# A change to a kernel

A Trainium2 kernel in raw Bass. Each change is traced through the code before it is run; then its result is given, and at the end why.

## The inputs

From the reference program:

~~~python
D_MODEL = 1024
BATCH = 1
SEQ = 256
DEPTH = 2
HEAD_DIM = 64
NORM_EPS = 1e-6
NEG = -1e30
N_EVEN = (DEPTH + 1) // 2
N_ODD = DEPTH // 2
A_HEADS = 8
A_PATTERNS = ((128, 1), (512, 4), (2048, 16))
A_WIDTH = A_HEADS * HEAD_DIM
B_HEADS = 8
B_Q_LORA = D_MODEL // 4
B_KV_LORA = D_MODEL // 8
B_NOPE = HEAD_DIM
B_ROPE = HEAD_DIM // 2
B_V = HEAD_DIM
B_QBLOCK = 128
ROPE_THETA = 10000.0
B_WIDTH = B_HEADS * B_V
IN_E_WIDTH = 3 * A_WIDTH + B_Q_LORA + B_KV_LORA + B_ROPE
MIX_E_WIDTH = A_WIDTH + B_WIDTH
C_HEADS = D_MODEL // HEAD_DIM
C_WIDTH = C_HEADS * HEAD_DIM
GRID_W = 64
NA_ROWS = 8
NA_COLS = 16
NA_KEY_COLS = 2 * NA_COLS
D_FF = ((8 * D_MODEL // 3 + 255) // 256) * 256
N_EXPERTS = 8
TOP_K = 2
D_FF_EXPERT = 7 * D_MODEL // 2
kernel_name = "hybrid_dilated_mla_natten_moe_encoder"
_drawn_inputs = setup_inputs
def setup_inputs(seed: int = 0) -> dict:
    key = jax.random.key(seed)
    keys = iter(jax.random.split(key, 32))
    f32 = jnp.float32
    def normal(shape, fan_in):
        return jax.random.normal(next(keys), shape, f32) * (fan_in ** -0.5)
    def gain(shape):
        return 1.0 + 0.05 * jax.random.normal(next(keys), shape, f32)
    return {
        "x": jax.random.normal(next(keys), (BATCH, SEQ, D_MODEL), f32),
        "ln_mix_e": gain((N_EVEN, D_MODEL)),
        "w_in_e": normal((N_EVEN, D_MODEL, IN_E_WIDTH), D_MODEL),
        "mla_q_norm": gain((N_EVEN, B_Q_LORA)),
        "mla_w_uq": normal((N_EVEN, B_Q_LORA, B_HEADS * (B_NOPE + B_ROPE)), B_Q_LORA),
        "mla_kv_norm": gain((N_EVEN, B_KV_LORA)),
        "mla_w_ukv": normal((N_EVEN, B_KV_LORA, B_HEADS * (B_NOPE + B_V)), B_KV_LORA),
        "w_out_e": normal((N_EVEN, MIX_E_WIDTH, D_MODEL), MIX_E_WIDTH),
        "ln_ffn_e": gain((N_EVEN, D_MODEL)),
        "ffn_w_gate": normal((N_EVEN, D_MODEL, D_FF), D_MODEL),
        "ffn_w_up": normal((N_EVEN, D_MODEL, D_FF), D_MODEL),
        "ffn_w_down": normal((N_EVEN, D_FF, D_MODEL), D_FF),
        "ln_mix_o": gain((N_ODD, D_MODEL)),
        "na_w_qkv": normal((N_ODD, D_MODEL, 3 * C_WIDTH), D_MODEL),
        "na_rpb": 0.1 * jax.random.normal(next(keys), (N_ODD, C_HEADS, 2 * NA_ROWS - 1, 2 * NA_COLS - 1), f32),
        "na_w_out": normal((N_ODD, C_WIDTH, D_MODEL), C_WIDTH),
        "ln_ffn_o": gain((N_ODD, D_MODEL)),
        "moe_router": normal((N_ODD, D_MODEL, N_EXPERTS), D_MODEL),
        "moe_w_gate": normal((N_ODD, N_EXPERTS, D_MODEL, D_FF_EXPERT), D_MODEL),
        "moe_w_up": normal((N_ODD, N_EXPERTS, D_MODEL, D_FF_EXPERT), D_MODEL),
        "moe_w_down": normal((N_ODD, N_EXPERTS, D_FF_EXPERT, D_MODEL), D_FF_EXPERT),
        "ln_final": gain((D_MODEL,)),
    }
def setup_inputs(seed=0):
    import zlib
    import numpy as np
    out = dict(_drawn_inputs(seed))
    spreads = {}
    factors = {'mla_q_norm': 4.611,
     'mla_kv_norm': 3.174,
     'ln_mix_o': 4.27,
     'na_rpb': 3.966,
     'ln_ffn_o': 3.456}
    for name, (base, spread) in spreads.items():
        noise = np.random.default_rng([zlib.crc32(name.encode()), seed]).standard_normal(out[name].shape)
        drawn = base * np.exp(spread * noise) if base else spread * noise
        out[name] = __import__('jax').numpy.asarray(drawn.astype(out[name].dtype))
    for name, factor in factors.items():
        out[name] = (out[name] * factor).astype(out[name].dtype)
    return out
~~~

## The kernel

This version passes the check below. Parts that the changes do not touch are left out, as marked.

~~~python
from contextlib import ExitStack
import numpy as np
import concourse.bass as bass
from concourse import mybir
ALU = mybir.AluOpType
ACT = mybir.ActivationFunctionType
F32 = mybir.dt.float32
F32R = mybir.dt.float32r
BF16 = mybir.dt.bfloat16
I32 = mybir.dt.int32
U32 = mybir.dt.uint32
AX_X = mybir.AxisListType.X
P = 128
D = 1024
SEQ = 256
T = SEQ // P
KD = D // P
# ... lines 18 to 24 left out
BK = HD + ROPE
D_FF = 2816
E, EFF = 8, 3584
# ... lines 28 to 30 left out
UNIT = 2048
# ... lines 32 to 44 left out
X_TILES = {1: 0, 2: 4, 3: 8, 4: 12}
XN_ROWS = {"na": 2, 4: 4}
# ... lines 47 to 52 stand in the diff
C_ID, C_TRI, C_IOTA, C_ONES = 1152, 1280, 1408, 1664
C_TOK, C_FREE = 1792, 1800
C_ALL = 1802
def constants():
# ... lines 57 to 75 left out
    c[:, C_TRI:C_TRI + P] = np.triu(np.ones((P, P)), 1)
# ... lines 77 to 98 left out
def trunk(nc, x, ln_mix_e, w_in_e, mla_q_norm, mla_w_uq, mla_kv_norm, mla_w_ukv, w_out_e,
          ln_ffn_e, ffn_w_gate, ffn_w_up, ffn_w_down, ln_mix_o, na_w_qkv, na_rpb, na_w_out,
          ln_ffn_o, moe_router, moe_w_gate, moe_w_up, moe_w_down, ln_final, gain_cols, tables, out):
    with ExitStack() as ctx:
        def sb(name, shape, dt=F32):
            return ctx.enter_context(nc.sbuf_tensor(name, shape, dt))
        def sem(name):
            return ctx.enter_context(nc.semaphore(name))
        raw = sb("raw", [P, RING, UNIT])
        w_hi = sb("w_hi", [P, PARTS, UNIT], F32R)
        w_lo = sb("w_lo", [P, PARTS, UNIT], F32R)
        xres = sb("xres", [P, T, D])
        xn = sb("xn", [P, T, D])
        t_hi = sb("t_hi", [P, KD, SEQ], F32R)
        t_lo = sb("t_lo", [P, KD, SEQ], F32R)
        h_hi = sb("h_hi", [P, 2, HALF], F32R)
        h_lo = sb("h_lo", [P, 2, HALF], F32R)
        kc_rest = sb("kc_rest", [P, 2, D], F32R)
        gain_t = sb("gain_t", [P, 4, KD])
        r_row = sb("r_row", [P, SEQ])
        rq = sb("rq", [P, T])
        lat_gain = sb("lat_gain", [P, QL + KVL])
        router = sb("router", [P, KD, E])
# ... lines 122 to 127 stand in the diff
        qk_lo = sb("qk_lo", [P, 4096], F32R)
# ... lines 129 to 135 stand in the diff
        def heads_of(w, offset, n, k):
            return w[:, offset:offset + n].rearrange("p (m s) -> p m s", m=k)
# ... lines 138 to 145 left out
        lat_t = [[heads_of(w, 3072, 1024, 2)[:, h, :] for h in range(2)]
                 + [v.rearrange("p k s -> p (k s)")[:, 512 * h:512 * h + 512] for h in range(4)]
                 + [hid_w[:, h, :] for h in range(2)]
                 for w, v, hid_w in ((qk_hi, t_hi, h_hi), (qk_lo, t_lo, h_lo))]
# ... lines 150 to 172 left out
        vc = part_of(0, 2048).rearrange("p (t c) -> p t c", t=T)
        rpb = [part_of(o, 8 * RPB_RUN).rearrange("p (h f) -> p h f", h=8) for o in (2048, 7168)]
# ... lines 175 to 180 stand in the diff
        pick = qk_hi[:, 3072:3328].rearrange("p (t s) -> p t s", t=T)
        comb = qk_hi[:, 3328:3584]
        pick_c = part_of(4608, 256).rearrange("p (t s) -> p t s", t=T)
        r = part_of(4864, 256)
        logits = r[:, 0:16].rearrange("p (t e) -> p t e", t=T)
        top_v = r[:, 16:32].rearrange("p (t e) -> p t e", t=T)
        top_f = r[:, 32:48].rearrange("p (t e) -> p t e", t=T)
        one_ab = r[:, 48:80].rearrange("p (t c e) -> p t c e", t=T, c=2)
        gate = r[:, 80:96].rearrange("p (t e) -> p t e", t=T)
        mask = r[:, 96:112].rearrange("p (t e) -> p t e", t=T)
# ... lines 191 to 196 left out
        top_i = sb("top_i", [P, T, 8], U32)
# ... lines 198 to 200 left out
        row_i = sb("row_i", [P, 1], U32)
        sum_d = [nc.dram_tensor(f"moe_sum{i}", (SEQ + P, D), F32, kind="Internal").ap() for i in range(2)]
        y_tok = part_of(6400, 1024)
        token_in = tab[:, C_TOK:C_TOK + 4 * T].rearrange("p (t c) -> p t c", t=T)
        rs_next, rs_s = sb("rs_next", [P, 1]), sb("rs_s", [P, 1])
        free_row = sb("free_row", [P, 1])
        row_next, gate_next = sb("row_next", [P, 1], U32), sb("gate_next", [P, 1])
        row_s, gate_s = sb("row_s", [P, 1], U32), sb("gate_s", [P, 1])
        over = sb("over", [P, 1], I32)
# ... lines 210 to 225 left out
        lat_in, router_in, rpb_in = sem("lat_in"), sem("router_in"), sem("rpb_in")
        tab_b = sem("tab_b")
# ... lines 228 to 233 stand in the diff
        std_done, rstd_done, xn_ready = sem("std_done"), sem("rstd_done"), sem("xn_ready")
        t_mm, t_hi_done, t_lo_done = sem("t_mm"), sem("t_hi_done"), sem("t_lo_done")
# ... lines 236 to 246 left out
        h_hi_done, h_lo_done = sem("h_hi_done"), sem("h_lo_done")
        route_v, route_mm, route_a = sem("route_v"), sem("route_mm"), sem("route_a")
# ... lines 249 to 254 stand in the diff
        y_out, y_rest = sem("y_out"), sem("y_rest")
        scat_mm, y_add, gate_ready = sem("scat_mm"), sem("y_add"), sem("gate_ready")
        xn_hi_done, xn_lo_done = sem("xn_hi_done"), sem("xn_lo_done")
        route_step = sem("route_step")
# ... lines 259 to 276 left out
        def moe_sweep(eng, first, middle, edge, last, sweep, ahead=None):
            base = U_MOE + sweep * E * MOE_UNITS
            first(base, sweep)
            with eng.Fori(0, E - 1) as e:
                if ahead is not None:
# ... lines 282 to 292 left out
        def _(sp):
            def load(u, src):
# ... lines 295 to 297 left out
                dst = raw[:, u.raw, 0:k * n].rearrange("p (k n) -> p k n", k=k)
                sp.dma_start(dst, src).then_inc(raw_full[u.raw], 16)
            for t in range(T):
                sp.dma_start(xres[:, t, :], x[0, t * P:(t + 1) * P, :]).then_inc(x_in[t], 16)
            for half, full in enumerate((w0_full, raw_full[0])):
                dst = raw[:, 0, half * UNIT // 2:(half + 1) * UNIT // 2].rearrange("p (k n) -> p k n", k=KD // 2)
                sp.dma_start(dst, w_in[:, 4 * half:4 * half + 4, 3 * A_W:3 * A_W + QL]).then_inc(full, 16)
            for i, (c0, n) in list(enumerate(IN_COLS))[1:]:
# ... lines 306 to 322 left out
            def gate_up(e, j, base, c):
                cols = bass.ds(j * HALF, HALF)
                for i, w in enumerate((w_eg, w_eg, w_eu, w_eu)):
# ... lines 326 to 359 left out
        def _(act):
            act.dma_start(tab[:, C_ID:C_ID + P], tables[:, C_ID:C_ID + P]).then_inc(ident_in, 16)
            act.dma_start(gain_t[:], gain_cols.rearrange("p (n k) -> p n k", n=4)).then_inc(gain_in[0], 16)
# ... lines 363 to 407 left out
            for i in range(4):
                act.wait_ge(t_mm, i + 1)
                for k in (2 * i, 2 * i + 1):
                    last = act.activation(t_hi[:, k, :], banks[:, i, (k % 2) * SEQ:(k % 2 + 1) * SEQ], ACT.Copy,
                                          scale=gain_t[:, 0, k:k + 1])
# ... lines 413 to 419 left out
            act.dma_start(router[:], moe_router[0].rearrange("(k p) n -> p k n", p=P)).then_inc(router_in, 16)
# ... lines 421 to 461 left out
            act.copy(mask_b[:], tab[:, C_MASK:C_MASK + GRID_W]).then_inc(tab_b, 1)
# ... lines 463 to 488 left out
            def softmax(n, kind, h):
                b = n % 4
                act.wait_ge(max_ready, n + 1)
                for t in range(T):
                    src = (banks[:, S_BANK[b]] if kind == "latent" else prob[:, b])[:, t * SEQ:(t + 1) * SEQ]
                    last = act.activation(prob[:, b, t * SEQ:(t + 1) * SEQ], src, ACT.Exp,
                                          bias=neg_max[:, b, t:t + 1],
                                          scale=BK ** -0.5 if kind == "latent" else 1.0,
# ... lines 497 to 528 left out
            def ffn_act(j, jj):
# ... lines 530 to 532 left out
                act.copy(h_hi[:, jj, :], hid[:]).then_inc(h_hi_done, 1)
# ... lines 534 to 546 left out
            def qkv_out(i):
# ... lines 548 to 556 left out
                else:
                    act.wait_ge(rstd_done, 6)
                    for t in range(T):
                        last = act.activation(vc[:, t, 256 * (i - 8):256 * (i - 8) + 256], src[:, t, :], ACT.Copy,
                                              scale=rstd[:, t:t + 1])
# ... lines 562 to 590 left out
            for i in range(4):
                act.wait_ge(t_mm, 20 + i + 1)
                for k in (2 * i, 2 * i + 1):
                    last = act.activation(x_t[:, k, :], banks[:, i, (k % 2) * SEQ:(k % 2 + 1) * SEQ], ACT.Copy,
                                          scale=gain_t[:, 3, k:k + 1])
# ... lines 596 to 600 left out
            warm(ACT.Exp)
            act.wait_ge(route_v, 2)
# ... lines 603 to 621 stand in the diff
            def hid_t_hi(s, slot=0):
                act.wait_ge(ht_mm, s + 1)
# ... lines 624 to 627 left out
            def y_scaled(u, v, sweep):
# ... lines 629 to 631 left out
                for c in range(2):
                    act.activation(y_tok[:, c * HALF:(c + 1) * HALF], banks[:, c, :], ACT.Copy,
                                   scale=gate_s[:]).then_inc(y_free, 1)
# ... lines 635 to 663 left out
            def edge(e, base, sweep):
                v = e + sweep * E
                s = v * MOE_STEPS + (MOE_STEPS - 1)
                for c in (36, 37, 38, 39):
# ... lines 668 to 674 stand in the diff
                    hi(unit_of(base, e, c))
                act.wait_ge(rs_set, v + 2)
# ... lines 677 to 714 left out
        def _(dve):
# ... lines 716 to 719 left out
            def lo(u, n=UNIT):
                dve.wait_ge(hi_done, u.count())
                dve.tensor_tensor(w_lo[:, u.part, 0:n], raw[:, u.raw, 0:n],
                                  w_hi[:, u.part, 0:n].bitcast(F32), ALU.subtract).then_inc(lo_done, 1)
            def norm_apply(n, gain):
                for t in range(T):
                    col = slice(t, t + 1)
                    dve.wait_ge(ss_done, 8 + t + 1)
                    dve.tensor_scalar(mean_sq[:, col], sums_sq[:, col], 1.0 / D, EPS, ALU.mult,
                                      ALU.add).then_inc(ms_done, 1)
# ... lines 730 to 733 left out
                    dve.scalar_tensor_tensor(out=xn[:, t, :], in0=xres[:, t, :], scalar=rstd[:, col],
                                             in1=gain_rows[gain], op0=ALU.mult, op1=ALU.mult).then_inc(xn_ready, 1)
            def turned_lo(q, n, bank):
                for i in range(4):
                    dve.wait_ge(t_hi_done, 4 * q + i + 1)
                    for k in (2 * i, 2 * i + 1):
                        last = dve.scalar_tensor_tensor(
                            out=t_lo[:, k, :], in0=banks[:, bank + i, (k % 2) * SEQ:(k % 2 + 1) * SEQ],
                            scalar=gain_t[:, n, k:k + 1], in1=t_hi[:, k, :].bitcast(F32),
                            op0=ALU.mult, op1=ALU.subtract)
                    last.then_inc(t_lo_done, 1)
            def row_factors(n):
                dve.wait_ge(ss_done, 2 * n + 2)
                dve.tensor_scalar(mean_sq[:], sums_sq[:], 1.0 / D, EPS, ALU.mult, ALU.add).then_inc(ms_done, 2)
# ... lines 748 to 754 left out
            def split_t_lo(q):
                for i in range(4):
                    dve.wait_ge(t_hi_done, 4 * q + i + 1)
                    dve.tensor_tensor(t_lo[:, 2 * i:2 * i + 2, :],
                                      banks[:, i, :].rearrange("p (k s) -> p k s", k=2),
                                      t_hi[:, 2 * i:2 * i + 2, :].bitcast(F32), ALU.subtract).then_inc(t_lo_done, 1)
            dve.wait_ge(gain_in[0], 16)
            for i in range(4):
# ... lines 763 to 770 left out
                dve.tensor_tensor(w_lo[:, 0, cut], raw[:, 0, cut], w_hi[:, 0, cut].bitcast(F32),
                                  ALU.subtract).then_inc(w0_lo if i < 3 else lo_done, 1)
            dve.wait_ge(ss_done, 2)
            dve.tensor_scalar(mean_sq[:], sums_sq[:], 1.0 / D, EPS, ALU.mult, ALU.add).then_inc(ms_done, 2)
            dve.tensor_copy(ident_b[:], ident).then_inc(tab_b, 1)
# ... lines 776 to 784 left out
            def rest(dst, dst_hi, bank, n_out):
                dve.wait_ge(proj_out, n_out)
                dve.tensor_tensor(dst, banks[:, bank, :].rearrange("p (a b) -> p a b", a=2), dst_hi.bitcast(F32),
                                  ALU.subtract).then_inc(qk_rest, 1)
# ... lines 789 to 796 left out
            def in_rest(i):
                if i < 4:
                    rest_queries(qa_t, i - 2, 4 + i % 4, i + 1)
                else:
                    c = slice(2 * (i - 4), 2 * (i - 4) + 2)
                    dve.wait_ge(proj_out, i + 1)
                    dve.tensor_tensor(ka_t[1][:, c, :], k_tmp_a[:, i - 4], ka_t[0][:, c, :].bitcast(F32),
                                      ALU.subtract).then_inc(qk_rest, 1)
            def k_scale(i):
# ... lines 806 to 808 left out
                dve.tensor_tensor(k_tmp_a[:, i - 4], banks[:, 4 + i % 4, :].rearrange("p (a b) -> p a b", a=2), both,
                                  ALU.mult).then_inc(k_scaled, 1)
# ... lines 811 to 814 left out
            dve.tensor_scalar(lat_ms[:, 2:4], lat_ss[:, 2:4], 1.0 / KVL, EPS, ALU.mult, ALU.add).then_inc(lat_v, 1)
# ... lines 816 to 830 left out
            def rope(x1, x2, c, s, tmp, y1, y2, step):
# ... lines 832 to 834 left out
                dve.tensor_tensor(tmp(3), x2, c, ALU.mult).then_inc(lat_v, 1)
                dve.wait_ge(lat_v, step + 1)
                dve.tensor_tensor(y1, tmp(0), tmp(1), ALU.subtract)
                dve.tensor_tensor(y2, tmp(2), tmp(3), ALU.add).then_inc(lat_v, 1)
# ... lines 839 to 863 left out
            for h in range(BH):
                dve.wait_ge(lat_a, 6 + h)
                dve.tensor_tensor(lat_t[1][h][0:BK, :], banks[0:BK, h % 4, :], lat_t[0][h][0:BK, :].bitcast(F32),
                                  ALU.subtract).then_inc(lat_v, 1)
            def row_max(n, kind, h):
# ... lines 869 to 873 left out
                if kind == "latent":
# ... lines 875 to 877 left out
                    dve.tensor_scalar(neg_max[:, b, :], neg_max[:, b, :], BK ** -0.5, None,
                                      ALU.mult).then_inc(max_ready, 1)
# ... lines 880 to 902 left out
            def head_group(g, col):
# ... lines 904 to 907 left out
                for t in range(T):
                    dve.tensor_tensor(
# ... lines 910 to 912 left out
                        ALU.mult).then_inc(xn_ready if g % 2 else heads_out, 1)
# ... lines 914 to 921 left out
            def residual(bank, u):
                dve.wait_ge(used, u + 1)
                for t in range(T):
                    both = xres[:, t, :].rearrange("p (a b) -> p a b", a=2)
                    dve.tensor_tensor(both, both, banks[:, bank + 2 * t:bank + 2 * t + 2, :],
                                      ALU.add).then_inc(x_tile, 1)
            def residual_by_half(n, bank, u, factor=None):
                for c in range(2):
# ... lines 930 to 933 left out
                    for t in range(T):
                        cols = xres[:, t, c * HALF:(c + 1) * HALF]
                        out_half = banks[:, bank + 2 * t + c, :]
                        if factor is None:
                            dve.tensor_tensor(cols, cols, out_half, ALU.add).then_inc(x_tile, 1)
                        else:
                            dve.scalar_tensor_tensor(out=cols, in0=out_half, scalar=factor[:, t:t + 1], in1=cols,
                                                     op0=ALU.mult, op1=ALU.add).then_inc(x_tile, 1)
# ... lines 942 to 947 left out
            def ffn_dve(u_g, u_u, j, jj):
                dve.wait_ge(used, u_g.count())
                both = lambda w: w.rearrange("p (k s) -> p k s", k=2)
                dve.tensor_tensor(both(act_g), both(banks[:, 4 + 2 * jj, :]),
                                  r_row[:].unsqueeze(1).broadcast_to([P, 2, SEQ]), ALU.mult).then_inc(gate_scaled, 1)
                dve.wait_ge(silu_done, j + 1)
                dve.wait_ge(used, u_u.count())
                dve.tensor_tensor(hid[:], act_g[:], banks[:, 5 + 2 * jj, :], ALU.mult).then_inc(hid_done, 1)
                dve.wait_ge(h_hi_done, j + 1)
                dve.tensor_tensor(h_lo[:, jj, :], hid[:], h_hi[:, jj, :].bitcast(F32),
                                  ALU.subtract).then_inc(h_lo_done, 1)
# ... lines 959 to 972 left out
            def rest_keys(u):
                dve.wait_ge(proj_out, 12 + u + 1)
                dve.tensor_tensor(kc_t[1][u], k_tmp_c[:, u], kc_t[0][u].bitcast(F32), ALU.subtract).then_inc(qk_rest, 1)
            for i in range(8):
# ... lines 977 to 979 left out
                else:
                    dve.wait_ge(used, U_QKV + i + 1)
                    dve.wait_ge(row_out, 3)
                    dve.tensor_tensor(k_tmp_c[:, i - 4], banks[:, 4 + i % 4, :].rearrange("p (a b) -> p a b", a=2),
                                      r_row[:].unsqueeze(1).broadcast_to([P, 2, SEQ]), ALU.mult).then_inc(k_scaled, 1)
                if i >= 5:
                    rest_keys(i - 5)
# ... lines 987 to 992 stand in the diff
                row_max(n, "neighbourhood", n - 16)
                if n in (19, 21, 22):
# ... lines 995 to 1000 left out
            def x_lo(t):
                dve.wait_ge(xn_hi_done, t + 1)
                dve.tensor_tensor(xn_split[1][:, t, :], xres[:, t, :], xn_split[0][:, t, :].bitcast(F32),
                                  ALU.subtract).then_inc(xn_lo_done, 1)
            dve.wait_ge(x_tile, X_TILES[4])
            for t in range(T):
                dve.tensor_copy(xn_split[0][:, t, :], xres[:, t, :]).then_inc(xn_hi_done, 1)
            x_lo(0)
# ... lines 1009 to 1016 stand in the diff
            last.then_inc(route_step, 1)
            dve.wait_ge(route_step, 2)
            dve.wait_ge(std_done, 8)
            dve.reciprocal(rstd[:], std[:]).then_inc(rstd_done, 2)
            for t in range(T):
                dve.max_index(out=top_i[:, t, :], in_max=top_v[:, t, :], in_values=logits[:, t, :])
            dve.tensor_tensor(top_w[:, :, 0], top_v[:, :, 1], top_v[:, :, 0], ALU.subtract).then_inc(route_step, 1)
            dve.wait_ge(route_step, 3)
            dve.tensor_copy(top_f[:], top_i[:]).then_inc(route_step, 1)
            dve.wait_ge(route_step, 4)
            experts = tab[:, C_IOTA:C_IOTA + E].unsqueeze(1).unsqueeze(1).broadcast_to([P, T, 2, E])
# ... lines 1028 to 1038 stand in the diff
            dve.tensor_scalar(place[:], place[:], -1.0, None, ALU.add).then_inc(route_v, 1)
            dve.wait_ge(route_v, 3)
            for t in range(T):
                last = dve.tensor_scalar(pick[:, t, :], tab[:, C_IOTA:C_IOTA + P], place[:, t, 0:1], None,
                                         ALU.is_equal)
            last.then_inc(pick_ready, 1)
            dve.tensor_reduce(most, banks[:, 6, 16:24], AX_X, ALU.max).then_inc(route_step, 1)
            dve.wait_ge(route_a, 1)
            dve.tensor_scalar(top_w[:, :, 2], top_w[:, :, 1], 1.0, None, ALU.add).then_inc(route_step, 1)
            dve.wait_ge(route_step, 7)
            dve.tensor_copy(over[:], most).then_inc(over_set, 1)
            dve.wait_ge(route_step, 8)
            dve.reciprocal(top_w[:, :, 2], top_w[:, :, 2]).then_inc(route_step, 1)
            dve.wait_ge(route_step, 9)
            dve.tensor_tensor(top_w[:, :, 3], top_w[:, :, 1], top_w[:, :, 2], ALU.mult).then_inc(route_step, 1)
            dve.wait_ge(route_step, 10)
            for t in range(T):
                last = dve.tensor_scalar(gate[:, t, :], one_ab[:, t, 0, :], top_w[:, t, 2:3], None, ALU.mult)
            last.then_inc(route_step, 1)
            dve.wait_ge(route_step, 11)
            for t in range(T):
# ... lines 1060 to 1081 stand in the diff
                                         op0=ALU.mult, op1=ALU.mult).then_inc(hid_done, 1)
            def slot_norm(v, steps):
# ... lines 1084 to 1087 left out
            def hid_t_lo(s, slot=0):
                dve.wait_ge(h_hi_done, s + (FFN_STEPS + 1))
                dve.tensor_tensor(h_lo[:, slot, :], banks[:, 6, :], h_hi[:, slot, :].bitcast(F32),
                                  ALU.subtract).then_inc(h_lo_done, 1)
            def slot_rows(v):
                found = banks[:, 7, SEQ:SEQ + 4]
                dve.wait_ge(idx_mm, v + 1)
                dve.tensor_scalar(free_row[:], found[:, 2:3], tab[:, C_FREE:C_FREE + 1], tab[:, C_FREE + 1:C_FREE + 2],
                                  ALU.mult, ALU.add).then_inc(slot_step, 1)
# ... lines 1097 to 1100 left out
                dve.tensor_tensor(row_next[:], found[:, 0:1], free_row[:], ALU.add).then_inc(idx_ready, 1)
# ... lines 1102 to 1106 left out
            def y_split(v):
                for c in range(2):
                    cols = slice(c * HALF, (c + 1) * HALF)
                    dve.wait_ge(y_out, v * 2 + (c + 1))
                    dve.tensor_tensor(y_lo[:, cols], banks[:, c, :], y_hi[:, cols].bitcast(F32),
                                      ALU.subtract).then_inc(y_rest, 1)
            def add_y(v):
                dve.wait_ge(gate_ready, v + 1)
                for i, (t, c) in enumerate(((0, 0), (1, 0), (0, 1), (1, 1))):
# ... lines 1116 to 1119 left out
                    dve.scalar_tensor_tensor(out=cols, in0=banks[:, SCAT_BANK[i], :], scalar=gate_e[:, t:t + 1],
                                             in1=cols, op0=ALU.mult, op1=ALU.add).then_inc(y_add, 1)
# ... lines 1122 to 1153 left out
            def edge(e, base, sweep):
                v = e + sweep * E
                s = v * MOE_STEPS + (MOE_STEPS - 1)
                for c in (36, 37, 38, 39):
                    lo(unit_of(base, e, c))
# ... lines 1159 to 1165 stand in the diff
                    lo(unit_of(base, e, c))
                gated(s + 1)
# ... lines 1168 to 1202 left out
        def _(pe):
# ... lines 1204 to 1210 left out
            def transpose_xn(q, before):
                for t in range(T):
                    pe.wait_ge(xn_ready, before + t + 1)
                    for i in range(4):
                        for k in range(2):
                            c = (2 * i + k) * P
                            last = pe.transpose(banks[:, i, (2 * k + t) * P:(2 * k + t + 1) * P],
                                                xn[:, t, c:c + P], ident)
                        if t == T - 1:
                            last.then_inc(t_mm, 1)
            def columns(u, bank, n, transposed, split=None):
                pe.wait_ge(lo_done, u.count())
                hi_w, lo_w = unit_parts(u, KD, n)
                for m in range(2):
                    cut = slice(m * P, (m + 1) * P)
                    dst = banks[:, bank, m * 256:m * 256 + (256 if transposed else n)]
                    for k in range(KD):
                        if split is not None and m == 0 and k % 2 == 0:
                            pe.wait_ge(t_lo_done, 4 * split + k // 2 + 1)
                        if transposed:
                            last = three(dst, hi_w[:, k, cut], lo_w[:, k, cut], t_hi[:, k, :], t_lo[:, k, :],
                                         k == 0, k == KD - 1)
                        else:
                            last = three(dst, t_hi[:, k, cut], t_lo[:, k, cut], hi_w[:, k, :], lo_w[:, k, :],
                                         k == 0, k == KD - 1)
# ... lines 1236 to 1258 left out
            def turn_x(n, bank):
                for c in range(2):
                    for t in range(T):
                        pe.wait_ge(x_tile, 4 * (n - 1) + 2 * c + t + 1)
                        for k in range(4):
                            kk = 4 * c + k
# ... lines 1265 to 1268 left out
            def keep_busy(bank, n):
                for _ in range(n):
                    pe.matmul(banks[:, bank, :].rearrange("p (r c) -> p r c", r=4), ident_b[:],
                              ident_b[:].unsqueeze(1).broadcast_to([P, 4, P]), start=True, stop=True)
# ... lines 1273 to 1348 left out
            def scores(n, kind, h):
# ... lines 1350 to 1371 left out
                for t in range(T):
                    dst = banks[:, b, t * SEQ:(t + 1) * SEQ]
# ... lines 1374 to 1494 left out
            turn_x(3, 0)
            pe.wait_ge(router_in, 16)
# ... lines 1497 to 1524 stand in the diff
                for t in range(T):
# ... lines 1526 to 1528 left out
            def turn_rows(g):
                pe.wait_ge(x_tok_in, g * 16 + 16)
                for k in range(KD):
                    last = pe.transpose(banks[:, 2 + k // 4, (k % 4) * P:(k % 4 + 1) * P],
                                        x_tok[:, k * P:(k + 1) * P], ident)
                    if k % 4 == 3:
                        last.then_inc(gath_mm, 1)
            def gate_up(base, units, gathered=None, bank=4, between=None, slot=None):
                for i in range(4):
                    if slot is not None and i == 2:
                        slots(slot)
# ... lines 1540 to 1551 stand in the diff
            def moe_down(base, units, s, start=False, stop=False, which=(0, 1), slot=0):
                pe.wait_ge(h_hi_done, s + (FFN_STEPS + 1))
# ... lines 1554 to 1559 left out
            def turn_hid(s):
                pe.wait_ge(hid_done, s + (FFN_STEPS + 1))
                for k in range(4):
                    last = pe.transpose(banks[:, 6, k * P:(k + 1) * P], hid[:, k * P:(k + 1) * P], ident)
                last.then_inc(ht_mm, 1)
            def turn_pick(v):
                pe.wait_ge(pickc_ready, v + 1)
                pe.wait_ge(y_add, v * 4 + 1)
                for t in range(T):
                    last = pe.transpose(banks[:, 7, t * P:(t + 1) * P], pick_c[:, t, :], ident)
                last.then_inc(comb_mm, 1)
            def scatter(v, s):
# ... lines 1572 to 1574 left out
                for i, (t, c) in enumerate(((0, 0), (1, 0), (0, 1), (1, 1))):
# ... lines 1576 to 1578 left out
                    dst, lhs = banks[:, SCAT_BANK[i], :], comb[:, t * P:(t + 1) * P]
                    pe.matmul(dst, lhs, y_hi[:, cols], start=True, stop=False)
                    pe.matmul(dst, lhs, y_lo[:, cols], start=False, stop=True).then_inc(scat_mm, 1)
# ... lines 1582 to 1598 left out
            def edge(e, base, sweep):
                v = e + sweep * E
                s = v * MOE_STEPS + (MOE_STEPS - 1)
                gate_up(base, [(e, 34 + i, 0) for i in range(4)])
# ... lines 1603 to 1609 stand in the diff
                gate_up(base, [(e, 46 + i, 0) for i in range(4)])
                pe.wait_ge(y_free, (v - sweep) * 2 + 2)
# ... lines 1612 to 1633 left out
        def _(pool):
# ... lines 1635 to 1648 left out
            pool.dma_start(tab[:, 0:C_ID], tables[:, 0:C_ID]).then_inc(tables_in, 16)
            pool.dma_start(tab[:, C_TRI:C_ALL], tables[:, C_TRI:C_ALL]).then_inc(tables_in, 16)
# ... lines 1651 to 1655 left out
            for h in range(AH):
# ... lines 1657 to 1663 left out
                pool.tensor_scalar(b, tab[:, C_DIST:C_DIST + 512], 2.0 ** -(h + 1), None, ALU.mult).then_inc(bias_step, 1)
                pool.wait_ge(bias_step, h + 1)
                pool.tensor_tensor(b, b, tab[:, C_LNC:C_LNC + 512], ALU.add).then_inc(bias_ready, 1)
            pool.wait_ge(bias_ready, AH)
            pool.wait_ge(used, U_IN + 8)
            for w in (t_hi, t_lo):
# ... lines 1670 to 1678 left out
            def pick_rows(e, v, places):
# ... lines 1680 to 1685 left out
                for t in range(T):
                    last = pool.tensor_scalar(pick_x[:, t, :], places, place_x[:, t:t + 1], None, ALU.is_equal)
# ... lines 1688 to 1694 stand in the diff
            def add_rows(v, sweep):
                n = v - sweep
# ... lines 1697 to 1699 left out
                pool.indirect_dma_start(out=sum_d[sweep], out_offset=bass.IndirectOffsetOnAxis(ap=row_s[:], axis=0),
                                        in_=y_tok[:], in_offset=None, compute_op=ALU.add).then_inc(sum_in, 16)
                pool.wait_ge(sum_in, 16 * n + 16)
                pool.engine_nop().then_inc(add_done, 1)
            def experts(sweep):
                places = tab[:, C_IOTA + P * sweep:C_IOTA + P * (sweep + 1)]
                if sweep:
                    pool.wait_ge(y_add, 4 + 1)
                else:
                    pool.wait_ge(route_v, 4)
# ... lines 1710 to 1719 left out
                if not sweep:
                    pool.wait_ge(gain_in[3], 16)
                    for t in range(T):
                        pool.tensor_tensor(xn[:, t, :], xres[:, t, :], gain_rows[1], ALU.mult).then_inc(xg_ready, 1)
# ... lines 1724 to 1751 left out
def kernel(**inputs):
# ... lines 1753 to 1757 left out
    arrays["in_gain_cols"] = np.ascontiguousarray(np.concatenate(
        [inputs[n].reshape(KD, P).T for n in ("ln_mix_e", "ln_ffn_e", "ln_mix_o", "ln_ffn_o")], axis=1))
# ... lines 1760 to 1766 left out
~~~

## The check

Each version is built for the chip and then run in the instruction-level simulator with its race detector on. The run must end, and the outputs must be finite and agree with the reference within bounds. A version can fail by a data race, a semaphore race, a deadlock, NaN or inf, wrong values, a read of memory that it has not written, or a refusal by the build. The simulator fills memory that was never written with NaN and refuses most reads of bytes that still belong to an earlier tile.

## Change 1, to the kernel above

~~~diff
--- before.py
+++ after.py
@@ -47,6 +47,7 @@
 BY_HALF = (U_OUT0, U_OUT1)
 S_BANK, T_BANK = (0, 1, 2, 7), (3, 6)
 SCAT_BANK = (6, 7, 2, 3)
+PAIR_BANK = (2, 3, 0, 1)
 C_DIST, C_LNC = 0, 512
 C_COS, C_SIN = 1024, 1056
 C_MASK = 1088
@@ -122,6 +123,8 @@
         tab = sb("tab", [P, C_ALL])
         mask_b = sb("mask_b", [P, GRID_W], BF16)
         ident_b = sb("ident_b", [P, P], BF16)
+        rank_b = sb("rank_b", [P, 2, P], BF16)
+        mask_m = sb("mask_m", [P, T, E], BF16)
         zero_b = sb("zero_b", [P, P], BF16)
         small = sb("small", [P, 77])
         qk_hi = sb("qk_hi", [P, 4096], F32R)
@@ -129,7 +132,6 @@
         arena = sb("arena", [P, 8928])
         banks = ctx.enter_context(nc.psum_tensor("banks", [P, 8, HALF], F32))
         ident = tab[:, C_ID:C_ID + P]
-        tri = tab[:, C_TRI:C_TRI + P]
         ones = tab[:, C_ONES:C_ONES + P]
         def part_of(offset, n):
             return arena[:, offset:offset + n]
@@ -175,6 +177,7 @@
         gain_rows = [part_of(7424, D), part_of(3072, D)]
         act_g = part_of(0, 512)
         hid = part_of(512, 512)
+        logits_t = hid[0:E, 0:SEQ]
         x_t = part_of(1024, 2048).rearrange("p (k s) -> p k s", k=KD)
         xn_split = [w[:, 0:T * D].rearrange("p (t c) -> p t c", t=T) for w in (qk_hi, qk_lo)]
         y_hi, y_lo = (w[:, T * D:T * D + D] for w in (qk_hi, qk_lo))
@@ -228,6 +231,9 @@
         ident_in, w0_full, w0_hi, w0_lo = sem("ident_in"), sem("w0_full"), sem("w0_hi"), sem("w0_lo")
         warm_z, diag_ready, row_mm, row_out = sem("warm_z"), sem("diag_ready"), sem("row_mm"), sem("row_out")
         k_scaled = sem("k_scaled")
+        rank_in = sem("rank_in")
+        lt_mm, lt_out = sem("lt_mm"), sem("lt_out")
+        route_m = sem("route_m")
         rs_in, rs_set, xg_ready = sem("rs_in"), sem("rs_set"), sem("xg_ready")
         half_mm, gate_scaled = sem("half_mm"), sem("gate_scaled")
         ss_done, ms_done = sem("ss_done"), sem("ms_done")
@@ -249,6 +255,7 @@
         over_set = sem("over_set")
         pick_step, pick_ready, gath_mm = sem("pick_step"), sem("pick_ready"), sem("gath_mm")
         gath_hi, gath_lo = sem("gath_hi"), sem("gath_lo")
+        pair_mm, pair_hi, pair_lo = sem("pair_mm"), sem("pair_hi"), sem("pair_lo")
         pickc_ready = sem("pickc_ready")
         comb_mm, comb_out = sem("comb_mm"), sem("comb_out")
         ht_mm = sem("ht_mm")
@@ -603,19 +610,19 @@
             act.activation(top_w[:, :, 1], top_w[:, :, 0], ACT.Exp).then_inc(route_a, 1)
             warm(ACT.Silu)
             hi(Unit(U_MOE + 2))
-            def gather_hi(v):
+            def gather_hi(v, sweep):
                 for i in range(2):
-                    act.wait_ge(gath_mm, v * 2 + (i + 1))
+                    act.wait_ge(gath_mm, (v - sweep) * 2 + (i - 1))
                     act.copy(t_hi[:, 4 * i:4 * i + 4, 0:P],
                              banks[:, 2 + i, :].rearrange("p (k s) -> p k s", k=4)).then_inc(gath_hi, 1)
             def first_hi(v):
-                for i in range(2):
-                    act.wait_ge(gath_mm, v * 2 + (i + 1))
-                    for k in range(4):
-                        kk = 4 * i + k
-                        last = act.activation(t_hi[:, kk, 0:P], banks[:, 2 + i, k * P:(k + 1) * P], ACT.Copy,
+                for i, b in enumerate(PAIR_BANK):
+                    act.wait_ge(pair_mm, v // E * 4 + i + 1)
+                    for k in range(2):
+                        kk = 2 * i + k
+                        last = act.activation(t_hi[:, kk, 0:P], banks[:, b, k * P:(k + 1) * P], ACT.Copy,
                                               scale=gain_t[:, 3, kk:kk + 1])
-                    last.then_inc(gath_hi, 1)
+                    last.then_inc(pair_hi, 1)
             def silu(u, bank=4):
                 act.wait_ge(used, u.count())
                 act.activation(act_g[:], banks[:, bank, :], ACT.Silu, scale=rs_s[:]).then_inc(silu_done, 1)
@@ -668,7 +675,7 @@
                     hi(unit_of(base, e, c))
                 silu(unit_of(base, e, 37))
                 hi(unit_of(base, e, 40))
-                gather_hi(v + 1)
+                gather_hi(v + 1, sweep)
                 hi(unit_of(base, e, 41))
                 hid_t_hi(s)
                 for c in (42, 43, 44, 45):
@@ -987,6 +994,8 @@
             rest_keys(3)
             lo(Unit(U_QKV + 11))
             dve.wait_ge(rpb_in, 64)
+            dve.tensor_copy(rank_b[:, 0, :], tab[:, C_TRI:C_TRI + P])
+            dve.tensor_copy(rank_b[:, 1, :], ones).then_inc(rank_in, 1)
             for n in range(16, 16 + CH):
                 if n == 29:
                     head_group(2, 0)
@@ -1009,8 +1018,10 @@
             x_lo(1)
             dve.wait_ge(ss_done, 8)
             dve.tensor_scalar(mean_sq[:], sums_sq[:], 1.0 / D, EPS, ALU.mult, ALU.add).then_inc(ms_done, 2)
+            dve.wait_ge(lt_mm, 1)
+            dve.tensor_copy(logits_t, banks[0:E, 4, 0:SEQ]).then_inc(lt_out, 1)
             dve.wait_ge(route_mm, 1)
-            dve.tensor_copy(logits[:], banks[:, 4:6, 0:E]).then_inc(route_step, 1)
+            dve.tensor_copy(logits[:], banks[:, 5, 0:T * E].rearrange("p (t e) -> p t e", t=T)).then_inc(route_step, 1)
             dve.wait_ge(route_step, 1)
             for t in range(T):
                 last = dve.max(out=top_v[:, t, :], in_=logits[:, t, :])
@@ -1028,11 +1039,13 @@
             chosen = top_f[:, :, 0:2].unsqueeze(3).broadcast_to([P, T, 2, E])
             dve.tensor_tensor(one_ab[:], chosen, experts, ALU.is_equal).then_inc(route_step, 1)
             dve.wait_ge(route_step, 5)
-            dve.tensor_tensor(mask[:], one_ab[:, :, 0, :], one_ab[:, :, 1, :], ALU.add).then_inc(route_v, 1)
+            dve.tensor_tensor(mask_m[:], one_ab[:, :, 0, :], one_ab[:, :, 1, :], ALU.add).then_inc(route_v, 1)
+            dve.tensor_tensor(mask[:], one_ab[:, :, 0, :], one_ab[:, :, 1, :], ALU.add).then_inc(route_m, 1)
             dve.wait_ge(rstd_done, 8)
             dve.tensor_tensor(top_w[:, :, 0], top_w[:, :, 0], rstd[:], ALU.mult).then_inc(route_v, 1)
             dve.tensor_copy(token_in[:, :, 3:4], rstd[:].unsqueeze(2)).then_inc(rs_in, 1)
             dve.wait_ge(route_mm, 2)
+            dve.wait_ge(route_m, 1)
             dve.scalar_tensor_tensor(out=place[:], in0=banks[:, 6, 0:16].rearrange("p (t e) -> p t e", t=T),
                                      scalar=1.0, in1=mask[:], op0=ALU.add, op1=ALU.mult).then_inc(route_step, 1)
             dve.wait_ge(route_step, 6)
@@ -1060,22 +1073,22 @@
                 last = dve.scalar_tensor_tensor(out=gate[:, t, :], in0=one_ab[:, t, 1, :], scalar=top_w[:, t, 3:4],
                                                 in1=gate[:, t, :], op0=ALU.mult, op1=ALU.add)
             last.then_inc(route_v, 1)
-            def gather_lo(v):
+            def gather_lo(v, sweep):
                 for i in range(2):
-                    dve.wait_ge(gath_hi, v * 2 + (i + 1))
+                    dve.wait_ge(gath_hi, (v - sweep) * 2 + (i - 1))
                     dve.tensor_tensor(t_lo[:, 4 * i:4 * i + 4, 0:P],
                                       banks[:, 2 + i, :].rearrange("p (k s) -> p k s", k=4),
                                       t_hi[:, 4 * i:4 * i + 4, 0:P].bitcast(F32), ALU.subtract).then_inc(gath_lo, 1)
             def first_lo(v):
-                for i in range(2):
-                    dve.wait_ge(gath_hi, v * 2 + (i + 1))
-                    for k in range(4):
-                        kk = 4 * i + k
-                        last = dve.scalar_tensor_tensor(out=t_lo[:, kk, 0:P], in0=banks[:, 2 + i, k * P:(k + 1) * P],
+                for i, b in enumerate(PAIR_BANK):
+                    dve.wait_ge(pair_hi, v // E * 4 + i + 1)
+                    for k in range(2):
+                        kk = 2 * i + k
+                        last = dve.scalar_tensor_tensor(out=t_lo[:, kk, 0:P], in0=banks[:, b, k * P:(k + 1) * P],
                                                         scalar=gain_t[:, 3, kk:kk + 1],
                                                         in1=t_hi[:, kk, 0:P].bitcast(F32), op0=ALU.mult,
                                                         op1=ALU.subtract)
-                    last.then_inc(gath_lo, 1)
+                    last.then_inc(pair_lo, 1)
             def gated(s, bank=5):
                 dve.wait_ge(silu_done, s + (FFN_STEPS + 1))
                 dve.scalar_tensor_tensor(out=hid[:], in0=banks[:, bank, :], scalar=rs_s[:], in1=act_g[:],
@@ -1159,7 +1172,7 @@
                 gated(s)
                 slot_norm(v + 1, s + 1)
                 lo(unit_of(base, e, 40))
-                gather_lo(v + 1)
+                gather_lo(v + 1, sweep)
                 lo(unit_of(base, e, 41))
                 hid_t_lo(s)
                 for c in (42, 43, 44, 45):
@@ -1497,28 +1510,33 @@
             for k in range(KD):
                 if k % 2 == 0:
                     pe.wait_ge(t_hi_done, 20 + k // 2 + 1)
-                for t in range(T):
-                    last = pe.matmul(banks[:, 4 + t, 0:E], x_t[:, k, t * P:(t + 1) * P], router[:, k, :],
-                                     start=(k == 0), stop=(k == KD - 1))
+                last = pe.matmul(banks[0:E, 4, 0:SEQ], router[:, k, :], x_t[:, k, :], start=(k == 0), stop=(k == KD - 1))
+            last.then_inc(lt_mm, 1)
+            keep_busy(7, 3)
+            pe.wait_ge(lt_out, 1)
+            for t in range(T):
+                last = pe.transpose(banks[:, 5, t * E:(t + 1) * E], logits_t[:, t * P:(t + 1) * P], ident[0:E, 0:E])
             last.then_inc(route_mm, 1)
-            keep_busy(7, 5)
+            keep_busy(7, 8)
             pe.wait_ge(route_v, 1)
-            pe.matmul(banks[:, 6, 0:E], tri, mask[:, 0, :], start=True, stop=True)
-            pe.matmul(banks[:, 6, E:2 * E], tri, mask[:, 1, :], start=True, stop=False)
-            pe.matmul(banks[:, 6, E:2 * E], ones, mask[:, 0, :], start=False, stop=True)
-            pe.matmul(banks[:, 6, 2 * E:3 * E], ones, mask[:, 0, :], start=True, stop=False)
-            pe.matmul(banks[:, 6, 2 * E:3 * E], ones, mask[:, 1, :], start=False, stop=True).then_inc(route_mm, 1)
+            pe.wait_ge(rank_in, 1)
+            tri_b, ones_b = rank_b[:, 0, :], rank_b[:, 1, :]
+            pe.matmul(banks[:, 6, 0:E], tri_b, mask_m[:, 0, :], start=True, stop=True)
+            pe.matmul(banks[:, 6, E:2 * E], tri_b, mask_m[:, 1, :], start=True, stop=False)
+            pe.matmul(banks[:, 6, E:2 * E], ones_b, mask_m[:, 0, :], start=False, stop=True)
+            pe.matmul(banks[:, 6, 2 * E:3 * E], ones_b, mask_m[:, 0, :], start=True, stop=False)
+            pe.matmul(banks[:, 6, 2 * E:3 * E], ones_b, mask_m[:, 1, :], start=False, stop=True).then_inc(route_mm, 1)
             keep_busy(7, 8)
             def gather(v, sweep):
                 pe.wait_ge(pick_ready, sweep + 1)
                 for k in range(KD):
-                    dst = banks[:, 2 + k // 4, (k % 4) * P:(k % 4 + 1) * P]
+                    dst = banks[:, PAIR_BANK[k // 2], (k % 2) * P:(k % 2 + 1) * P]
                     for t in range(T):
                         for i in range(2):
                             last = pe.matmul(dst, xn_split[i][:, t, k * P:(k + 1) * P], pick[:, t, :],
                                              start=(t == 0 and i == 0), stop=(t == 1 and i == 1))
-                    if k % 4 == 3:
-                        last.then_inc(gath_mm, 1)
+                    if k % 2 == 1:
+                        last.then_inc(pair_mm, 1)
             def slots(v):
                 pe.wait_ge(pickx_ready, v + 1)
                 pe.wait_ge(rs_in, 1)
@@ -1540,12 +1558,12 @@
                     if between is not None and i == 2:
                         turn_hid(between)
                     u = unit_of(base, *units[i])
-                    if gathered is not None and i < 2:
-                        pe.wait_ge(gath_lo, gathered * 2 + i + 1)
                     pe.wait_ge(lo_done, u.count())
                     hi_w, lo_w = unit_parts(u, 4, HALF)
                     for k in range(4):
                         kk = 4 * (i % 2) + k
+                        if gathered is not None and i < 2 and k % 2 == 0:
+                            pe.wait_ge(pair_lo, gathered // E * 4 + kk // 2 + 1)
                         last = three(banks[:, bank + i // 2, :], t_hi[:, kk, 0:P], t_lo[:, kk, 0:P],
                                      hi_w[:, k, :], lo_w[:, k, :], kk == 0, kk == KD - 1)
                     last.then_inc(used, 1)
@@ -1603,7 +1621,7 @@
                 turn_rows(e + sweep * (E - 1))
                 moe_down(base, [(e, 38 + i, 0) for i in range(2)], s - 1)
                 turn_hid(s)
-                pe.wait_ge(gath_lo, v * 2 + 4)
+                pe.wait_ge(gath_lo, (v - sweep) * 2 + 2)
                 gate_up(base, [(e, 40 + i, 0) for i in range(4)])
                 moe_down(base, [(e, 44 + i, 0) for i in range(2)], s, stop=True)
                 turn_hid(s + 1)
@@ -1688,7 +1706,8 @@
                 last.then_inc(pickx_ready, 1)
             def move_rows(v, g):
                 pool.wait_ge(rows_out, 16 * T)
-                pool.wait_ge(gath_mm, v * 2)
+                if g:
+                    pool.wait_ge(gath_mm, g * 2)
                 pool.wait_ge(idx_ready, v + 1)
                 pool.indirect_dma_start(out=x_tok[:], out_offset=None, in_=rows_d,
                                         in_offset=bass.IndirectOffsetOnAxis(ap=row_i[:], axis=0)).then_inc(x_tok_in, 16)
~~~

### Trace

1. The diff in order.
 - `PAIR_BANK = (2, 3, 0, 1)`: a bank list for the gather.
 - `rank_b` (bf16 [P,2,128], 512 B) and `mask_m` (bf16 [P,2,8], 32 B) are added to SBUF; the name `tri` goes.
 - `logits_t = hid[0:E, 0:SEQ]`: arena columns 512 to 767, partitions 0 to 7.
 - Seven semaphores: `rank_in`, `lt_mm`, `lt_out`, `route_m`, `pair_mm`, `pair_hi`, `pair_lo`.
 - ACT: `gather_hi(v, sweep)` recounts; `first_hi` walks four banks with pair semaphores.
 - DVE: two copies into `rank_b`; copies of bank 4 to `logits_t` and of bank 5 to `logits`; `mask` is made twice; `gather_lo` and `first_lo` are recounted.
 - PE: router matmul transposed, two transposes, bf16 rank matmuls, gather into four banks, new waits in `gate_up` and `edge`.
 - Pool: `move_rows` waits `g * 2` only `if g`.

2. Router matmul. `pe.matmul(banks[0:E, 4, 0:SEQ], router[:, k, :], x_t[:, k, :], ...)`: stationary [128,8], moving [128,256], output [8,256], both fp32, 1 KiB of one bank. This is lhsT.T @ rhs, so it holds the logits transposed. `x_t` chunks are covered by `t_hi_done` 21, 22, 23, 24 at k = 0, 2, 4, 6, and `router_in` is waited just above. The group starts at k=0 and stops at k=7. Legal and complete.

3. Transposes. DVE waits `lt_mm` 1, copies bank 4 to `logits_t` and raises `lt_out`. PE waits `lt_out` 1 and transposes [8,128] slices with `ident[0:E, 0:E]` into columns t*8 to t*8+7 of bank 5. Does the second transpose spoil the first? The Trainium skill's PSUM page says a first-flagged write clears bits over the bank, not data, and nothing accumulates here, so columns 0 to 7 stay. DVE then reads `banks[:, 5, 0:T * E]` as (t e), the layout written, after `route_mm` 1.

4. Can this handshake lock? DVE reaches `lt_mm` after `ms_done`; PE reaches its increment needing only `x_tile`, `router_in` and `t_hi_done`, which ACT raises after `t_mm`. DVE made its residual additions earlier. Neither PE input comes from DVE after `lt_mm`. PE's `keep_busy(7, 3)` needs nothing. No cycle in the printed lines.

5. Is the `hid` memory free? `vc` covers arena 0 to 2047 and held attention values. PE read those before its router matmuls, and DVE writes `logits_t` only after `lt_mm`, raised by a later PE matmul; the TensorE page states matmuls start and complete in program order. `x_t` begins at 1024, past column 767. The next write of `hid` is `gated(0)`, behind `silu_done`, which follows `used` from later PE matmuls. Both sides are ordered.

6. Rank operands. `rank_b[:, 0, :]` takes `tab[:, C_TRI:C_TRI + P]` and `rank_b[:, 1, :]` takes `ones`; the second raises `rank_in`. Has DVE seen the table loads? Both pool DMAs raise `tables_in`, 16 each; DVE's wait is in left-out lines. DVE already reads table columns in `rope` before this point, so a wait must precede that; as both DMAs share one semaphore, a full wait is 32. That rests on unprinted text, and nothing printed contradicts it.
 The first copy carries no increment; the VectorE queue is strict FIFO and the copies are disjoint, the same shape as `y1` and `y2` in `rope`.

7. Ranks. `mask_m` raises `route_v` to 1, `mask` raises `route_m` to 1. PE waits `route_v` 1 and `rank_in` 1 and multiplies bf16 by bf16. All entries are 0 or 1, exact in bf16; sums reach at most 256 and accumulate in fp32. The three groups in bank 6 keep their order, each closed before the next starts. DVE reads `mask` after `route_m` 1; before, that ordering came through PE's read, and now the new wait supplies it. `route_v` still counts 1, 2, 3, 4, so ACT's wait for 2 and DVE's for 3 are unmoved.

8. Gather, banks 0 and 1. For k = 0..7, `PAIR_BANK[k // 2]` gives 2,2,3,3,0,0,1,1 at columns 0 or 128. In sweep 0 banks 0 to 3 last held `turn_x(3, 0)`, read by ACT into `x_t`; PE passed `t_hi_done` 24 before. Free. `first_hi` bank i, k gives kk = 2i+k, matching; `pair_mm` waits are 1 to 4 and one increment comes per odd k, four in all. `first_lo` waits `pair_hi` 1 to 4 and raises `pair_lo` to 4.

9. Does `moe_down` overwrite banks 0 and 1 while `first_lo` reads them? `gate_up` with `gathered` waits at i=0: k=0 for 1, k=2 for 2; at i=1: kk=4 for 3, kk=6 for 4. All four bank reads end before later PE work, so the first down projection follows. Sweep 1 uses `v // E * 4` = 4 and waits 5 to 8.

10. Sweep 1 and banks 0, 1: the last expert of sweep 0 leaves y there, read by ACT and by `y_split`. `scatter` consumes `y_lo`, which DVE makes from those banks, and sweep 1's `first` follows sweep 0's `last`. The waits inside `scatter` are left out, but its matmul needs `y_lo`. It also runs only when an expert has more slots than 128, against an average of 64, if `over` gates it.

11. Later counts. `gath_mm` now rises only in `turn_rows`, 2 per g. At v=0, `gather_hi(1, 0)` waits 1 and 2. At v=3: 7, 8. At v=6: 13, 14. In sweep 1, v=8: `(9 - 1) * 2 - 1` = 15, 16, after 14 from seven earlier transposes. `gather_lo` matches on `gath_hi`. PE waits `gath_lo` `(v - sweep) * 2 + 2`: 2, 8, 14, then 16. All met and none early.

12. `move_rows`: for g, `x_tok` was last read by `turn_rows(g - 1)`, which brings `gath_mm` to g*2. For g=0 nothing has read it. The old wait also ordered the DMA after the first gather; is that still needed? `idx_ready` v+1 remains, coming from DVE after `idx_mm` of `slots(1)` on PE. The place of `x_tok` and of `slots(1)` is left out, but `gate_up` issues `slots(slot)` at i == 2, after the pair waits, if that is its call. Is `if g` safe should g be a loop value? `turn_rows` gets `e + sweep * (E - 1)`; pool's call is unprinted. If such a value is truthy, the wait is simply taken. How it answers a truth test is not shown.

13. Banks 2 and 3 again: `turn_rows(0)` writes them after PE passed `pair_lo` 4, so `first_lo` is done. Bank 4, read into `logits_t`, is rewritten by `gate_up` only after later route steps that follow `lt_out`.

14. Weighing. No printed line yields a fault. The riskiest new access is the gather into banks 0 and 1, closed by `pe.wait_ge(pair_lo, gathered // E * 4 + kk // 2 + 1)` on the reading side and `t_hi_done` 24 on the writing side. Residual doubt lies in DVE's table wait and `if g`. The forecast is a pass.

Verdict before the run: it passes the check (chance of passing: 83 in 100).

### Result

The version passed the check. It also gave the right result on a Trainium2 chip.

## Why change 1 passed

A near version failed with a data race:

~~~text
PsumBankConflict: PSUM bank conflict (core 0): DVE READ(banks) and the earlier Activation READ(banks) both use PSUM bank 2, partitions 0-31, and nothing orders them: the earlier instruction is Activation instruction #319 and engine DVE is only synchronized with Activation instructions through #316.
Prior Instruction I-1357 : ACT Activation out=[dt.float32r@t_hi_set+768:[[2048, 128], [1, 128]]] in=[dt.float32@banks_set+1408:[[4096, 128], [1, 128]], 0, dt.float32@gain_t_set+27:[[32, 128], [1, 1]], 0] func=ActivationFunctionType.Copy  update:S[block_hi]++1
[cut]
~~~

From that version to this one (the hunks that bear on the fault; 2 others are left out):

~~~diff
--- before.py
+++ after.py
@@ -48,4 +48,5 @@
 S_BANK, T_BANK = (0, 1, 2, 7), (3, 6)
 SCAT_BANK = (6, 7, 2, 3)
+PAIR_BANK = (2, 3, 0, 1)
 C_DIST, C_LNC = 0, 512
 C_COS, C_SIN = 1024, 1056
@@ -255,5 +256,5 @@
         pick_step, pick_ready, gath_mm = sem("pick_step"), sem("pick_ready"), sem("gath_mm")
         gath_hi, gath_lo = sem("gath_hi"), sem("gath_lo")
-        block_hi, block_lo = sem("block_hi"), sem("block_lo")
+        pair_mm, pair_hi, pair_lo = sem("pair_mm"), sem("pair_hi"), sem("pair_lo")
         pickc_ready = sem("pickc_ready")
         comb_mm, comb_out = sem("comb_mm"), sem("comb_out")
@@ -610,16 +611,17 @@
             warm(ACT.Silu)
             hi(Unit(U_MOE + 2))
-            def gather_hi(v):
+            def gather_hi(v, sweep):
                 for i in range(2):
-                    act.wait_ge(gath_mm, v * 2 + (i + 1))
+                    act.wait_ge(gath_mm, (v - sweep) * 2 + (i - 1))
                     act.copy(t_hi[:, 4 * i:4 * i + 4, 0:P],
                              banks[:, 2 + i, :].rearrange("p (k s) -> p k s", k=4)).then_inc(gath_hi, 1)
             def first_hi(v):
-                for i in range(2):
-                    act.wait_ge(gath_mm, v * 2 + (i + 1))
-                    for k in range(4):
-                        kk = 4 * i + k
-                        act.activation(t_hi[:, kk, 0:P], banks[:, 2 + i, k * P:(k + 1) * P], ACT.Copy,
-                                       scale=gain_t[:, 3, kk:kk + 1]).then_inc(block_hi, 1)
+                for i, b in enumerate(PAIR_BANK):
+                    act.wait_ge(pair_mm, v // E * 4 + i + 1)
+                    for k in range(2):
+                        kk = 2 * i + k
+                        last = act.activation(t_hi[:, kk, 0:P], banks[:, b, k * P:(k + 1) * P], ACT.Copy,
+                                              scale=gain_t[:, 3, kk:kk + 1])
+                    last.then_inc(pair_hi, 1)
             def silu(u, bank=4):
                 act.wait_ge(used, u.count())
@@ -1079,11 +1081,13 @@
                                       t_hi[:, 4 * i:4 * i + 4, 0:P].bitcast(F32), ALU.subtract).then_inc(gath_lo, 1)
             def first_lo(v):
-                for i in range(2):
-                    for k in range(4):
-                        kk = 4 * i + k
-                        dve.wait_ge(block_hi, v // E * KD + kk + 1)
-                        dve.scalar_tensor_tensor(out=t_lo[:, kk, 0:P], in0=banks[:, 2 + i, k * P:(k + 1) * P],
-                                                 scalar=gain_t[:, 3, kk:kk + 1], in1=t_hi[:, kk, 0:P].bitcast(F32),
-                                                 op0=ALU.mult, op1=ALU.subtract).then_inc(block_lo, 1)
+                for i, b in enumerate(PAIR_BANK):
+                    dve.wait_ge(pair_hi, v // E * 4 + i + 1)
+                    for k in range(2):
+                        kk = 2 * i + k
+                        last = dve.scalar_tensor_tensor(out=t_lo[:, kk, 0:P], in0=banks[:, b, k * P:(k + 1) * P],
+                                                        scalar=gain_t[:, 3, kk:kk + 1],
+                                                        in1=t_hi[:, kk, 0:P].bitcast(F32), op0=ALU.mult,
+                                                        op1=ALU.subtract)
+                    last.then_inc(pair_lo, 1)
             def gated(s, bank=5):
                 dve.wait_ge(silu_done, s + (FFN_STEPS + 1))
@@ -1527,11 +1531,11 @@
                 pe.wait_ge(pick_ready, sweep + 1)
                 for k in range(KD):
-                    dst = banks[:, 2 + k // 4, (k % 4) * P:(k % 4 + 1) * P]
+                    dst = banks[:, PAIR_BANK[k // 2], (k % 2) * P:(k % 2 + 1) * P]
                     for t in range(T):
                         for i in range(2):
                             last = pe.matmul(dst, xn_split[i][:, t, k * P:(k + 1) * P], pick[:, t, :],
                                              start=(t == 0 and i == 0), stop=(t == 1 and i == 1))
-                    if k % 4 == 3:
-                        last.then_inc(gath_mm, 1)
+                    if k % 2 == 1:
+                        last.then_inc(pair_mm, 1)
             def slots(v):
                 pe.wait_ge(pickx_ready, v + 1)
@@ -1559,6 +1563,6 @@
                     for k in range(4):
                         kk = 4 * (i % 2) + k
-                        if gathered is not None and i < 2:
-                            pe.wait_ge(block_lo, gathered // E * KD + kk + 1)
+                        if gathered is not None and i < 2 and k % 2 == 0:
+                            pe.wait_ge(pair_lo, gathered // E * 4 + kk // 2 + 1)
                         last = three(banks[:, bank + i // 2, :], t_hi[:, kk, 0:P], t_lo[:, kk, 0:P],
                                      hi_w[:, k, :], lo_w[:, k, :], kk == 0, kk == KD - 1)
~~~

The riskiest place is the first gather's hand-over between ACT and DVE, because both read the same PSUM result. The rule comes from the message and from the Trainium skill's PSUM page: two engines may not use one bank and quadrant at once unless ordered, and two reads count.

In the near version each of the eight ACT activations raised `block_hi`, and DVE's wait `v // E * KD + kk + 1` let it read chunk kk while ACT still read later chunks of the same bank. The message shows this in bank 2: the ACT read is of offset 1408, which is bank 2 (1024) plus 384, so k = 3, while DVE was synchronised only through #316, three activations before #319. That fits DVE's read for k = 0.

Here one bank holds one pair of chunks: `dst = banks[:, PAIR_BANK[k // 2], (k % 2) * P:(k % 2 + 1) * P]`. ACT raises `pair_hi` only by `last.then_inc(pair_hi, 1)`, after its second read of that bank, and `dve.wait_ge(pair_hi, v // E * 4 + i + 1)` keeps DVE out until then. DVE works on bank 2 while ACT reads bank 3, so overlap remains without sharing a bank. `pair_lo` then holds PE back.

The trace in hindsight. Step 8 decided it: pair counts and bank layout close the hand-over, though it never names the ACT against DVE read conflict that the layout avoids.

Step 13 speaks of `turn_rows(0)`, which belongs to sweep 0, where `pair_lo` 4 is the right count; the same argument for sweep 1 needs 8. The average of 64 in step 10 is 256 tokens times 2 over 8 experts.

Steps 6, 10 and 12 rested on left-out lines: DVE's table wait, the waits in `scatter`, and pool's `g` with `if g`. The pass settles for the simulator that the build accepts `if g` and that the table read is ordered; whether sweep 1 ran is not shown.

To carry over. When a PSUM hand-over between ACT and DVE is made finer than a bank, check that the first engine's last read of each bank precedes the signal that admits the second, since reads in one bank also conflict.
